# A change to a kernel

A Trainium2 kernel in Tile. Each change is traced through the code before it is run; then its result is given, and at the end why.

## The inputs

From the reference program:

~~~python
D_MODEL = 1024
BATCH = 1
SEQ = 1024
DEPTH = 1
FOX_HEADS = 8
FOX_HEAD_DIM = 128
FOX_WIDTH = FOX_HEADS * FOX_HEAD_DIM
FOX_BLOCK = 128
GDN_HEADS = 8
GDN_HEAD_K = 128
GDN_HEAD_V = 128
GDN_K_WIDTH = GDN_HEADS * GDN_HEAD_K
GDN_V_WIDTH = GDN_HEADS * GDN_HEAD_V
GDN_CONV = 4
GDN_CONV_CH = 2 * GDN_K_WIDTH + GDN_V_WIDTH
GDN_CHUNK = 64
D_FF = 2816
FFN_CONV = 3
EPS = 1e-6
IN_SIZES = (FOX_WIDTH, FOX_WIDTH, FOX_WIDTH, FOX_HEADS,
            GDN_K_WIDTH, GDN_K_WIDTH, GDN_V_WIDTH, GDN_HEADS, GDN_HEADS, GDN_V_WIDTH,
            D_MODEL, D_MODEL)
D_IN = sum(IN_SIZES)
kernel_name = "fox_gdn_parallel_hybrid_convffn"
_drawn_inputs = setup_inputs
def setup_inputs(seed: int = 0) -> dict:
    key = jax.random.key(seed)
    ks = jax.random.split(key, 20)
    L, D = DEPTH, D_MODEL
    nrm = jax.random.normal
    x = nrm(ks[0], (BATCH, SEQ, D), jnp.float32)
    norm_mix = 1.0 + 0.05 * nrm(ks[1], (L, D), jnp.float32)
    w_in = nrm(ks[2], (L, D, D_IN), jnp.float32) * D ** -0.5
    fox_f_bias = 3.0 + 0.5 * nrm(ks[3], (L, FOX_HEADS), jnp.float32)
    gdn_conv_w = nrm(ks[4], (L, GDN_CONV, GDN_CONV_CH), jnp.float32) * GDN_CONV ** -0.5
    gdn_a_log = jnp.log(jax.random.uniform(ks[5], (L, GDN_HEADS), jnp.float32, 1.0, 16.0))
    dt = jnp.exp(jax.random.uniform(ks[6], (L, GDN_HEADS), jnp.float32, math.log(1e-3), math.log(1e-1)))
    gdn_dt_bias = dt + jnp.log(-jnp.expm1(-dt))
    gdn_norm = 1.0 + 0.05 * nrm(ks[7], (L, GDN_HEAD_V), jnp.float32)
    w_branch_fox = nrm(ks[8], (L, FOX_WIDTH, D), jnp.float32) * FOX_WIDTH ** -0.5
    w_branch_gdn = nrm(ks[9], (L, GDN_V_WIDTH, D), jnp.float32) * GDN_V_WIDTH ** -0.5
    w_out = nrm(ks[10], (L, D, D), jnp.float32) * D ** -0.5
    norm_ffn = 1.0 + 0.05 * nrm(ks[11], (L, D), jnp.float32)
    w_up = nrm(ks[12], (L, D, 2 * D_FF), jnp.float32) * D ** -0.5
    ffn_conv_w = nrm(ks[13], (L, FFN_CONV, 2 * D_FF), jnp.float32) * FFN_CONV ** -0.5
    w_down = nrm(ks[14], (L, D_FF, D), jnp.float32) * D_FF ** -0.5
    norm_final = 1.0 + 0.05 * nrm(ks[15], (D,), jnp.float32)
    return {"x": x, "norm_mix": norm_mix, "w_in": w_in, "fox_f_bias": fox_f_bias,
            "gdn_conv_w": gdn_conv_w, "gdn_a_log": gdn_a_log, "gdn_dt_bias": gdn_dt_bias,
            "gdn_norm": gdn_norm, "w_branch_fox": w_branch_fox, "w_branch_gdn": w_branch_gdn,
            "w_out": w_out, "norm_ffn": norm_ffn, "w_up": w_up, "ffn_conv_w": ffn_conv_w,
            "w_down": w_down, "norm_final": norm_final}
def setup_inputs(seed=0):
    import zlib
    import numpy as np
    out = dict(_drawn_inputs(seed))
    spreads = {}
    factors = {'gdn_norm': 3.276}
    for name, (base, spread) in spreads.items():
        noise = np.random.default_rng([zlib.crc32(name.encode()), seed]).standard_normal(out[name].shape)
        drawn = base * np.exp(spread * noise) if base else spread * noise
        out[name] = __import__('jax').numpy.asarray(drawn.astype(out[name].dtype))
    for name, factor in factors.items():
        out[name] = (out[name] * factor).astype(out[name].dtype)
    return out
~~~

## The kernel

This version passes the check below. Parts that the changes do not touch are left out, as marked.

~~~python
from contextlib import ExitStack
import numpy as np
import concourse.bass as bass
import concourse.tile as tile
from concourse import mybir
from concourse.masks import make_identity
F32 = mybir.dt.float32
F32R = mybir.dt.float32r
AF = mybir.ActivationFunctionType
ALU = mybir.AluOpType
AX = mybir.AxisListType
PSUM = bass.MemoryType.PSUM
DRAM = bass.MemoryType.DRAM
P = 128
S = 1024
D = 1024
KD = D // P
NT = S // P
H = 8
NB = S // P
FF = 2816
KF = FF // P
EPS = 1e-6
NEG = -1e30
NVG = 4
VGW = 262
QSCALE = 128.0 ** -0.5
def take(gen, n):
    for _ in range(n):
        if next(gen, DONE) is DONE:
            return False
    return True
def run(gen):
    while True:
        try:
            next(gen)
        except StopIteration as e:
            return e.value
def finish(gen):
    for _ in gen:
        pass
DONE = object()
class Block:
    def __init__(self, tc, a, out, dbg=None):
        self.tc, self.nc, self.a, self.out, self.dbg = tc, tc.nc, a, out, dbg or {}
    def dump(self, name, ap):
        if name in self.dbg:
            self.nc.sync.dma_start(self.dbg[name], ap)
    def split(self, hi, lo, src, lo_eng=None):
        nc = self.nc
        nc.scalar.copy(hi, src)
        (lo_eng or nc.vector).tensor_tensor(lo, src, hi.bitcast(F32), ALU.subtract)
    def operand(self, src, lo_eng=None):
        oh = self.wt.tile([P, 512], F32R, tag="oh", bufs=4, name="oh")
        ol = self.wt.tile([P, 512], F32R, tag="ol", bufs=4, name="ol")
        self.split(oh, ol, src, lo_eng or self.nc.gpsimd)
        return oh, ol
    def wload(self, src):
        wr = self.st.tile([P, 1024], F32, tag="wr", bufs=3, name="wr")
        self.nc.sync.dma_start(wr, src)
        return wr
    def wsplit(self, src, lo_eng=None):
        wr = self.wload(src)
        return [self.operand(wr[:, 512 * i:512 * (i + 1)], lo_eng) for i in range(2)]
    def dense(self, src, ah, al):
        nc = self.nc
        w = self.wsplit(src)
        ps = self.mm.tile([P, 1024], F32, tag="mm2", bufs=2, name="mm")
        for k in range(KD):
            w_h, w_l = (t[:, (k % 4) * P:(k % 4 + 1) * P] for t in w[k // 4])
            for lhs, act, first, last in ((w_h, ah, True, False), (w_h, al, False, False), (w_l, ah, False, True)):
                for j in range(2):
                    sl = slice(j * 512, (j + 1) * 512)
                    nc.tensor.matmul(ps[:, sl], lhs, act[:, k, sl],
                                     start=(first and k == 0), stop=(last and k == KD - 1))
                    yield
        return ps
    def block_product(self, ps, w, b, first):
        (w_h, w_l), (b_h, b_l) = w, b
        for k in range(4):
            sl = slice(k * P, (k + 1) * P)
            for i, (lhs, rhs) in enumerate(((w_h, b_h), (w_h, b_l), (w_l, b_h))):
                self.nc.tensor.matmul(ps, lhs[:, sl], rhs[:, k, :], start=(first and k == 0 and i == 0),
                                      stop=(k == 3 and i == 2), skip_group_check=True)
                yield
    def bank(self):
        return self.mm.tile([P, 512], F32, tag="mm", bufs=6, name="mm")
    def strassen_lead(self, job, blk):
        w1 = self.wload(job[0])
        b, a = self.bank(), self.bank()
        yield from self.block_product(a, self.operand(w1[:, 0:512]), blk["11"], True)
        yield from self.block_product(b, self.operand(w1[:, 512:1024]), blk["21"], True)
        return b, a
    def strassen(self, jobs, blk, lead=(), pace=1):
        nc, sx = self.nc, self.sx
        v, g = nc.vector, nc.gpsimd
        product, bank = self.block_product, self.bank
        def comb(x, y, op):
            t = sx.tile([P, 512], F32, tag="ws", bufs=4, name="ws")
            v.tensor_tensor(t, x, y, op)
            return t
        def operands(i, job):
            w1, w2 = self.wload(job[0]), self.wload(job[1])
            a11, a12, a21, a22 = w1[:, 0:512], w1[:, 512:1024], w2[:, 0:512], w2[:, 512:1024]
            if i >= len(lead):
                yield self.operand(a11)
                yield self.operand(a12)
            s1 = comb(a21, a22, ALU.add)
            s2 = comb(s1, a11, ALU.subtract)
            s3 = comb(a11, a21, ALU.subtract)
            s4 = comb(a12, s2, ALU.subtract)
            for t in (s1, s2, s3, s4):
                yield self.operand(t)
            yield self.operand(a22)
        def lookahead(n):
            queue = []
            for i, job in enumerate(jobs):
                for o in operands(i, job):
                    queue.append(o)
                    if len(queue) > n:
                        yield queue.pop(0)
            yield from queue
        def temp(tag):
            return sx.tile([P, 512], F32, tag=tag, bufs=1, name=tag)
        left, right = slice(0, 512), slice(512, 1024)
        ops = lookahead(2)
        rest = []
        def advance():
            n = pace
            while n and rest:
                if next(rest[0], DONE) is DONE:
                    rest.pop(0)
                else:
                    n -= 1
        for i, (_, _, done) in enumerate(jobs):
            c1 = sx.tile([P, S], F32, tag="c", bufs=self.nc_, name="c1")
            if i < len(lead):
                b, a = lead[i]
            else:
                b, a = bank(), bank()
                yield from product(a, next(ops), blk["11"], True)
            p1 = temp("x1")
            nc.scalar.copy(p1, a)
            advance()
            if i >= len(lead):
                yield from product(b, next(ops), blk["21"], True)
            v.tensor_tensor(c1[:, left], b, p1, ALU.add)
            advance()
            c = bank()
            yield from product(c, next(ops), blk["t1"], True)
            advance()
            yield from product(a, next(ops), blk["t2"], False)
            u = temp("x2")
            nc.scalar.copy(u, a)
            c2 = sx.tile([P, S], F32, tag="c", bufs=self.nc_, name="c2")
            u5 = temp("x3")
            v.tensor_tensor(u5, c, u, ALU.add)
            advance()
            d, e = bank(), bank()
            yield from product(d, next(ops), blk["t3"], True)
            v.tensor_tensor(c2[:, right], d, u5, ALU.add)
            advance()
            yield from product(e, next(ops), blk["22"], True)
            v.tensor_tensor(c1[:, right], e, u5, ALU.add)
            rest.append(done(0, c1))
            advance()
            yield from product(d, next(ops), blk["t4"], False)
            v.tensor_tensor(c2[:, left], d, u, ALU.add)
            rest.append(done(1, c2))
            advance()
        for r in rest:
            finish(r)
    def blocks(self, pool, names):
        return {n: tuple(pool.tile([P, 4, 512], F32R, name=f"b{n}{x}") for x in "hl") for n in names}
    def block_sums(self, blk, x12, x22, sl, pool):
        v, g = self.nc.vector, self.nc.gpsimd
        def temp():
            return pool.tile([P, 4, P], F32, tag="tt", bufs=3, name="tt")
        def put(n, t):
            self.split(blk[n][0][:, :, sl], blk[n][1][:, :, sl], t, g)
        def part(n, i):
            return blk[n][i][:, :, sl].bitcast(F32)
        t1 = temp()
        v.tensor_tensor(t1, x12, part("11", 0), ALU.subtract)
        v.tensor_tensor(t1, t1, part("11", 1), ALU.subtract)
        t2 = temp()
        v.tensor_tensor(t2, x22, t1, ALU.subtract)
        put("t2", t2)
        put("t1", t1)
        t3 = temp()
        v.tensor_tensor(t3, x22, x12, ALU.subtract)
        put("t3", t3)
        t4 = temp()
        v.tensor_tensor(t4, part("21", 0), t2, ALU.subtract)
        v.tensor_tensor(t4, t4, part("21", 1), ALU.add)
        put("t4", t4)
    def small(self):
        return self.ms.tile([P, 512], F32, tag="ms", bufs=self.nms, name="ms")
    def rsqrt(self, out, x, mul, add):
        nc = self.nc
        nc.gpsimd.tensor_scalar(out, x, float(mul), float(add), op0=ALU.mult, op1=ALU.add)
        n = out.shape[-1]
        nh = self.nhalf[:, 0:1]
        if len(out.shape) == 3:
            nh = nh.unsqueeze(2).to_broadcast([out.shape[0], out.shape[1], n])
        elif n > 1:
            nh = nh.to_broadcast([out.shape[0], n])
        nc.gpsimd.tensor_tensor(out, out, nh, ALU.pow)
    def run(self):
        tc = self.tc
        def pool(stack, name, **kw):
            return stack.enter_context(tc.tile_pool(name=name, bufs=1, reuse_waits="tile", **kw))
        with ExitStack() as ctx:
            self.cp = ctx.enter_context(tc.tile_pool(name="const", bufs=1))
            self.dr = ctx.enter_context(tc.tile_pool(name="scratch", bufs=1, space=DRAM))
            self.constants()
            ctx.enter_context(tc.manual_schedule(engines={mybir.EngineType.PE}))
            psum, left, right = ExitStack(), ExitStack(), ExitStack()
            def banks(n, mm=False):
                psum.close()
                self.ms = pool(psum, "ps_ms", space=PSUM)
                self.nms = n
                if mm:
                    self.mm = pool(psum, "ps_mm", space=PSUM)
            banks(8)
            blk = self.blocks(pool(right, "hn", side="right"), ("11", "21", "22"))
            blk = self.head_in(blk, right)
            banks(2, True)
            self.st = pool(right, "stream", side="right")
            self.wt = pool(right, "weights", side="right")
            self.sx = pool(right, "sums", side="right")
            self.nc_ = 2
            self.project(blk, lambda: pool(left, "fox_in"))
            right.close()
            banks(3)
            self.st = pool(ctx, "stream2", side="right")
            so, sc = ExitStack(), ExitStack()
            self.so = pool(so, "so", side="right")
            self.mix(pool(left, "fox"), pool(sc, "scan", side="right"))
            sc.close()
            left.close()
            self.wt = pool(ctx, "weights2")
            banks(4, True)
            self.z = []
            for half in (1, 0):
                zs = ExitStack() if half == 0 else left
                zp = pool(zs, f"z{half}")
                self.z.insert(0, [zp.tile([P, 512], F32, name=f"z{half}{e}") for e in range(KD)])
            self.merge(so)
            banks(2, True)
            blk = self.blocks(pool(right, "hn2", side="right"), ("11", "21", "22"))
            jobs, lead = self.mix_out(blk, zs, lambda: pool(left, "hn2t"))
            self.sx = pool(left, "sums2")
            self.nc_ = 3
            self.ffn_up(pool(left, "up"), jobs, blk, lead)
            left.close()
            right.close()
            psum.close()
            self.mm = pool(psum, "ps_mm3", space=PSUM)
            self.ffn_down()
            psum.close()
    def constants(self):
        nc, a, cp = self.nc, self.a, self.cp
        self.ident = cp.tile([P, P], F32, name="ident")
        make_identity(nc, self.ident)
        self.ones = cp.tile([P, P], F32, name="ones")
        nc.gpsimd.memset(self.ones, 1.0)
        self.tri = cp.tile([P, P], F32, name="tri")
# ... lines 269 to 271 left out
        self.nhalf = cp.tile([P, 1], F32, name="nhalf")
        nc.gpsimd.memset(self.nhalf, -0.5)
        def load(name, shape, src):
            t = cp.tile(shape, F32, name=name)
            nc.scalar.dma_start(t, src)
            return t
# ... lines 278 to 286 left out
    def norm_rows(self, xt, pool, tag):
        nc = self.nc
        xn = pool.tile([P, D], F32, tag=tag + "n", bufs=2, name="nxn")
        ss = pool.tile([P, 1], F32, tag=tag + "s", bufs=2, name="nss")
        nc.scalar.activation(xn, xt, AF.Square, accum_out=ss)
        rs = pool.tile([P, 1], F32, tag=tag + "r", bufs=2, name="nrs")
        self.rsqrt(rs, ss, 1.0 / D, EPS)
        nc.vector.tensor_scalar(xn, xt, rs, None, op0=ALU.mult)
        return xn
    def head_in(self, blk, right):
        tc, nc, a = self.tc, self.nc, self.a
        self.vd = self.dr.tile([S, D], F32, name="vd")
        self.sm = self.cp.tile([P, NT, 24], F32, name="sm")
        with tc.tile_pool(name="hin", bufs=1) as pool, ExitStack() as px:
            xp = px.enter_context(tc.tile_pool(name="xin", bufs=1))
            blk = dict(blk, **self.blocks(pool, ("12",)))
            def part(k, t):
                hi, lo = blk[f"{k // 4 + 1}{t // 4 + 1}"]
                sl = slice(t % 4 * P, (t % 4 + 1) * P)
                return hi[:, k % 4, sl], lo[:, k % 4, sl]
            def wgroup(g, eng):
                wh = pool.tile([P, KD * VGW], F32R, tag="vwh", bufs=2, name="vwh")
                wl = pool.tile([P, KD * VGW], F32R, tag="vwl", bufs=2, name="vwl")
                for q in range(4):
                    sl = slice(q * 2 * VGW, (q + 1) * 2 * VGW)
                    wr = pool.tile([P, 2 * VGW], F32, tag="vwr", bufs=4, name="vwr")
                    nc.sync.dma_start(wr, a["w_tok"][g][:, sl])
                    self.split(wh[:, sl], wl[:, sl], wr, eng)
                return wh, wl
            def rows(g, t, wh, wl):
                ps = self.small()
                o = ps[:, 0:VGW]
                for k in range(KD):
                    w_h, w_l = wh[:, k * VGW:(k + 1) * VGW], wl[:, k * VGW:(k + 1) * VGW]
                    hi, lo = part(k, t)
                    nc.tensor.matmul(o, hi, w_h, start=(k == 0), stop=False)
                    nc.tensor.matmul(o, hi, w_l, start=False, stop=False)
                    nc.tensor.matmul(o, lo, w_h, start=False, stop=(k == KD - 1))
                ev = pool.tile([P, VGW], F32, tag="vev", bufs=3, name="vev")
                nc.scalar.copy(ev, o)
                lo = 0
                if g == 0:
                    nc.vector.tensor_copy(self.sm[:, t, :], ev[:, 0:24])
                    lo = 24
                c0 = g * VGW + lo - 24
                nc.sync.dma_start(self.vd[t * P:(t + 1) * P, c0:c0 + VGW - lo], ev[:, lo:VGW])
            def columns(xn, t):
                tsl = slice(t % 4 * P, (t % 4 + 1) * P)
                for g in range(2):
                    ps = self.small()
                    for j in range(4):
                        k = 4 * g + j
                        nc.tensor.transpose(ps[:, j * P:(j + 1) * P], xn[:, k * P:(k + 1) * P], self.ident)
                    tmp = xp.tile([P, 4, P], F32, tag="xt", bufs=2, name="ntmp")
                    nc.vector.tensor_tensor(tmp, ps.rearrange("p (k t) -> p k t", k=4),
                                            self.nm[:, 4 * g:4 * g + 4].unsqueeze(2).to_broadcast([P, 4, P]), ALU.mult)
                    hi, lo = blk[f"{g + 1}{t // 4 + 1}"]
                    self.split(hi[:, :, tsl], lo[:, :, tsl], tmp)
            def whole(n, sl):
                t = pool.tile([P, 4, P], F32, tag="tw", bufs=2, name="tw")
                hi, lo = blk[n]
                nc.gpsimd.tensor_tensor(t, hi[:, :, sl].bitcast(F32), lo[:, :, sl].bitcast(F32), ALU.add)
                return t
            for t in range(NT):
                xt = xp.tile([P, D], F32, tag="x", bufs=3, name="xt")
# ... lines 352 to 359 left out
            blk.update(self.blocks(right.enter_context(tc.tile_pool(name="hnt", bufs=1, side="right", reuse_waits="tile")),
# ... lines 361 to 371 left out
    def scalars(self):
        tc, nc = self.tc, self.nc
        cp = self.cp
        def tl(name, h=H):
            return cp.tile([P, h, NT], F32, name=name)
        sm = self.sm
        def col(i):
            return sm[:, :, 8 * i:8 * i + 8].rearrange("p t h -> p h t")
        def bc(x, h=H):
            return x.unsqueeze(2).to_broadcast([P, h, NT])
# ... lines 382 to 384 left out
        self.rows_d = self.dr.tile([2 * H * NT, P], F32, name="rows")
        with tc.tile_pool(name="scal", bufs=1) as pool:
            def tw(name):
                return pool.tile([P, 2 * H, NT], F32, name=name)
# ... lines 389 to 401 left out
            coef = pool.tile([P, 2 * H], F32, name="coef")
# ... lines 403 to 435 left out
            rT = pool.tile([P, P], F32, name="rT")
# ... lines 437 to 440 left out
    def row(self, pool, i, tag, bufs, tiles=slice(0, NT)):
        r = pool.tile([P, (tiles.stop - tiles.start) * P], F32, tag=tag, bufs=bufs, name=tag)
        self.nc.sync.dma_start(
            r, self.rows_d[i * NT + tiles.start:i * NT + tiles.stop, :].rearrange("t c -> (t c)").partition_broadcast(P))
        return r
    def project(self, blk, fox_pool):
        tc, nc, a = self.tc, self.nc, self.a
        dr, cp = self.dr, self.cp
        def spill(name, n=H):
            return [dr.tile([P, S], F32, name=f"{name}{h}") for h in range(n)]
# ... lines 451 to 454 left out
        rk, self.rq, self.brk, self.brk2, self.kbn = (
            cp.tile([P, H, NB], F32, name=n) for n in ("rk", "rq", "brk", "brk2", "kbn"))
        gs = ExitStack()
        pool = gs.enter_context(tc.tile_pool(name="gin", bufs=1, reuse_waits="tile"))
        halves = (slice(0, 512), slice(512, 1024))
        def tanh_half(src, sl, pool, tag):
            th = pool.tile([P, 512], F32, tag=tag, bufs=2 if tag == "th" else 4, name="th")
            nc.scalar.activation(th, src[:, sl], AF.Tanh, scale=0.5)
            return th
        def conv(i, h):
            def gen(_, c):
                w = self.cw[:, i * H + h]
                r = pool.tile([P, S], F32, tag="r", bufs=4, name="r")
                nc.scalar.activation(r, c, AF.Copy, scale=w[:, 3:4])
                yield
                for s in (1, 2, 3):
                    nc.vector.scalar_tensor_tensor(r[:, s:], c[:, :S - s], w[:, 3 - s:4 - s], r[:, s:],
                                                   op0=ALU.mult, op1=ALU.add)
                    yield
                th = [tanh_half(r, sl, pool, "th") for sl in halves]
                yield
                for t, sl in zip(th, halves):
                    nc.vector.scalar_tensor_tensor(r[:, sl], t, 1.0, r[:, sl], op0=ALU.add, op1=ALU.mult)
                tiles[i, h] = r
                if i == 2:
                    queue.append(products(h))
            return gen
        def spilled(dst):
            def gen(_, c):
                nc.sync.dma_start(dst, c)
                yield
            return gen
        def gate(e):
            def gen(_, c):
                nc.scalar.activation(c, c, AF.Tanh, scale=0.5)
                nc.sync.dma_start(self.gt_d[e], c)
                yield
            return gen
        def gz(h):
            def gen(_, c):
                th = [tanh_half(c, sl, self.sx, "ws") for sl in halves]
                yield
                for t, sl in zip(th, halves):
                    nc.vector.scalar_tensor_tensor(c[:, sl], t, 1.0, c[:, sl], op0=ALU.add, op1=ALU.mult)
                nc.sync.dma_start(self.gz_d[h], c)
            return gen
        def products(h):
# ... lines 502 to 504 left out
            def tok(src, g, dst, ssum):
# ... lines 506 to 509 left out
                if dst is not None:
                    t = pool.tile([P, 512], F32, tag="sp", bufs=4, name="sp")
                    nc.scalar.copy(t, ps)
                    nc.sync.dma_start(dst[h][:, halves[g]], t)
                if ssum is not None:
                    sq = pool.tile([P, P], F32, tag="sq", bufs=1, name="sq")
# ... lines 516 to 519 left out
            def decayed(g):
                eg = pool.tile([P, 512], F32, tag="eg", bufs=2, name="eg")
                nc.scalar.activation(eg, gr[g], AF.Exp)
                nc.gpsimd.tensor_tensor(eg, qT[:, halves[g]], eg, ALU.mult)
                nc.sync.dma_start(self.qd_d[h][:, halves[g]], eg)
            def decay(g):
                t = gr[g].rearrange("p (n c) -> p n c", n=4)
                nc.gpsimd.affine_select(out=t, in_=t, compare_op=ALU.is_ge, fill=NEG, base=0,
                                        pattern=[[0, 4], [1, P]], channel_multiplier=-1)
                for n in range(4):
                    nc.scalar.activation(t[:, n], t[:, n], AF.Exp, bias=self.ngc[:, h, 4 * g + n:4 * g + n + 1])
            def inner(src, dst):
                for g in range(2):
                    ps = self.small()
                    for j in range(4):
                        sl = slice((4 * g + j) * P, (4 * g + j + 1) * P)
                        nc.tensor.matmul(ps[:, j * P:(j + 1) * P], kT[:, sl], src[:, sl], start=True, stop=True)
                    t = pool.tile([P, 512], F32, tag="sp", bufs=4, name="sp")
                    nc.vector.tensor_tensor(t, ps, gr[g], ALU.mult)
                    nc.sync.dma_start(dst[h][:, halves[g]], t)
                    yield
            sums = [pool.tile([P, NB], F32, tag="ssum", bufs=2, name="ssum") for _ in range(2)]
# ... lines 542 to 558 left out
            yield
            yield from inner(kT, self.at_d)
            self.rsqrt(rk[:, h], sums[1], 1.0, 4 * EPS)
        def factors():
            v = nc.vector
            v.tensor_scalar(self.rq, self.rq, QSCALE, None, op0=ALU.mult)
            v.tensor_tensor(self.brk, self.beta, rk, ALU.mult)
            v.tensor_tensor(self.brk2, self.brk, rk, ALU.mult)
            v.scalar_tensor_tensor(self.kbn, self.brk2, -1.0, self.egc, op0=ALU.mult, op1=ALU.mult)
            v.tensor_scalar(self.brk, self.brk, 0.5, None, op0=ALU.mult)
        tiles, queue = {}, []
        chunks = [(a["w_gdn"][i * H + h], conv(i, h)) for h in range(H) for i in range(3)]
        for h in range(H):
            chunks += [(a["w_fox"][h], spilled(self.q_d[h])), (a["w_fox"][H + h], spilled(self.k_d[h]))]
        chunks += [(a["w_gate"][e], gate(e)) for e in range(2 * KD)]
        chunks += [(a["w_gz"][h], gz(h)) for h in range(H)]
        jobs = [(w1, w2, lambda i, c, d=(d1, d2): d[i](i, c))
                for (w1, d1), (w2, d2) in zip(chunks[::2], chunks[1::2])]
        heads, wait, inv, fox, left = 0, 50, None, None, len(jobs) * 84
        with ExitStack() as ix:
            for i, _ in enumerate(self.strassen(jobs, blk, pace=2)):
                left -= 1
                if heads < H:
                    if not queue:
                        wait = 50
                    elif wait:
                        wait -= 1
                    elif next(queue[0], DONE) is DONE:
                        queue.pop(0)
                        heads += 1
                        wait = 50
                    else:
                        wait = 7
                elif inv is None:
                    gs.close()
                    factors()
                    inv = self.inverse(ix.enter_context(tc.tile_pool(name="inv", bufs=1, reuse_waits="tile")))
                elif fox is None:
                    if i % 20 == 19 and not take(inv, 1):
                        ix.close()
                        fox = self.fox_first(fox_pool())
                elif left < 130 and left % 20 == 0:
                    take(fox, 1)
            finish(fox)
        self.dump("at0", self.at_d[0])
        self.dump("aq0", self.aq_d[0])
# ... lines 605 to 609 left out
    def inverse(self, ip):
        tc, nc, dr = self.tc, self.nc, self.dr
        Q = 64
        nt = ip.tile([P, Q, Q], F32, name="invn")
        y = ip.tile([P, Q, Q], F32, name="invy")
        br = ip.tile([P, Q], F32, name="invb")
        brt = ip.tile([Q, P], F32, name="invbt")
        self.br_d = dr.tile([Q, P], F32, name="brd")
        self.y_d = dr.tile([P, Q, Q], F32, name="yd")
        self.x_d = dr.tile([Q, Q, Q], F32, name="xd")
        self.brh = self.cp.tile([Q, H, NB], F32, name="brh")
# ... lines 621 to 643 left out
        for m in range(Q - 1):
            n, w = m + 1, Q - 1 - m
            cuts = (0, n) if n * w <= 512 else (0, n // 2, n)
            for i0, i1 in zip(cuts, cuts[1:]):
                tmp = ip.tile([P, 528], F32, tag="invt", bufs=1, name="invt")
# ... lines 649 to 661 left out
    def fox_raw(self, src):
        t = self.st.tile([P, S], F32, tag="wr", bufs=3, name="raw")
        self.nc.sync.dma_start(t, src)
        return t
    def fox_values(self, h):
        vr = self.st.tile([P, NT, P], F32, tag="wr", bufs=3, name="vr")
        self.nc.sync.dma_start(vr, self.vd[:, h * P:(h + 1) * P].rearrange("(t p) d -> p t d", p=P))
        return vr
    def fox_bias(self, h):
        nc = self.nc
        nc.sync.dma_start(self.cr, self.rows_d[(H + h) * NT:(H + h + 1) * NT, :].rearrange("t c -> (t c)")
                          .partition_broadcast(P))
        nc.gpsimd.affine_select(out=self.cd.rearrange("p (n c) -> p n c", n=NT),
                                in_=self.cr.rearrange("p (n c) -> p n c", n=NT),
                                compare_op=ALU.is_ge, fill=NEG, base=0, pattern=[[0, NT], [-1, P]],
                                channel_multiplier=1)
    def fox_query(self, q):
        self.nc.scalar.activation(self.qh, q, AF.Copy, scale=QSCALE)
        self.nc.vector.scalar_tensor_tensor(self.ql, q, QSCALE, self.qh.bitcast(F32), op0=ALU.mult, op1=ALU.subtract)
    def fox_first(self, pool):
        self.qh, self.ql, self.kh, self.kl = (pool.tile([P, S], F32R, name=n) for n in ("qh", "ql", "kh", "kl"))
        self.cr, self.cd = (pool.tile([P, S], F32, name=n) for n in ("cr", "cd"))
        self.vh, self.vl = (pool.tile([P, NT, P], F32R, name=n) for n in ("vh", "vl"))
        self.vf = pool.tile([P, 2, P], F32, name="vf")
# ... lines 686 to 694 left out
    def fox(self, pool):
        nc, a = self.nc, self.a
        if True:
            qh, ql, kh, kl, cr, cd, vh, vl, vf = (
                self.qh, self.ql, self.kh, self.kl, self.cr, self.cd, self.vh, self.vl, self.vf)
            def probs(t, pts):
# ... lines 701 to 703 left out
                p = pool.tile([P, n], F32, tag=f"p{t}", name=f"p{t}")
                mx = pool.tile([P, 4], F32, tag="mx", bufs=4, name="mx")
# ... lines 706 to 721 left out
                mm = pool.tile([P, 2], F32, tag="mm", bufs=4, name="mm")
# ... lines 723 to 727 left out
            def attend(h, half, pts):
                yps = self.ms.tile([P, 512], F32, tag="ya", bufs=1, name="ya")
                last = 4 * half + 3
                queue = []
                def product():
                    j, off, ops = queue.pop(0)
                    for i, (v, p) in enumerate(ops):
                        nc.tensor.matmul(yps[:, off:], v, p[:, off:] if j < last else p,
                                         start=(j == 0 and i == 0), stop=(j == last))
                for j in range(last + 1):
# ... lines 738 to 743 left out
                    if j < last:
                        ph = pool.tile([P, 512], F32R, tag="ph", bufs=3, name="ph")
                        pl = pool.tile([P, 512], F32R, tag="pl", bufs=3, name="pl")
                        self.split(ph[:, off:], pl[:, off:], tp[:, off:])
                        queue.append((j, off, ((vh[:, j, :], ph), (vh[:, j, :], pl), (vl[:, j, :], ph))))
                    else:
                        pf = pool.tile([P, P], F32, tag="pf", bufs=2, name="pf")
# ... lines 751 to 758 left out
                ye = pool.tile([P, 512], F32, tag="ye", bufs=1, name="ye")
# ... lines 760 to 782 left out
    def mix(self, fp, pool):
        tc, nc, a = self.tc, self.nc, self.a
        Q = 64
        self.yf_d, self.yg_d = ([self.dr.tile([P, S], F32, name=f"{n}{h}") for h in range(H)] for n in ("yfd", "ygd"))
        if True:
            def view(t):
                return t.rearrange("p (n c) -> p n c", n=NB)
            def prep(h):
                def ld(tag, src, bufs=3):
                    t = pool.tile([P, NB, P], F32, tag=tag, bufs=bufs, name=tag)
                    nc.sync.dma_start(t, view(src))
                    return t
                at = pool.tile([Q, NB, Q], F32, tag="sat", bufs=1, name="sat")
                nc.sync.dma_start(at, view(self.at_d[h])[0:Q, :, Q:P])
                x11 = pool.tile([Q, NB, Q], F32, tag="sx1", bufs=1, name="sx1")
                nc.sync.dma_start(x11, self.x_d[h * NB:(h + 1) * NB].rearrange("n m j -> m n j"))
                x22 = pool.tile([Q, NB, Q], F32, tag="sx2", bufs=1, name="sx2")
                y22 = self.y_d[Q + h * NB:Q + (h + 1) * NB].rearrange("n i c -> i n c")
                nc.sync.dma_start(x22, y22)
                xt = pool.tile([P, NB, P], F32, tag="sxt", bufs=3, name="sxt")
# ... lines 803 to 810 left out
                def bc(x, n=P):
                    return x[:, h, :].unsqueeze(2).to_broadcast([x.shape[0], NB, n])
# ... lines 813 to 818 left out
                u1 = pool.tile([Q, NB, Q], F32, tag="su1", bufs=1, name="su1")
# ... lines 820 to 828 left out
            def scan(h):
                xt, kt, kT, vb, aq, qd = ready.pop(h)
                o = self.so.tile([P, NB, P], F32, tag="so", bufs=3, name="so")
                sumo = self.so.tile([P, NB], F32, tag="sumo", bufs=3, name="sumo")
                st = None
                for n in range(NB):
                    us = self.ms.tile([P, 512], F32, tag="us", bufs=2, name="us")
                    r = vb[:, n, :]
                    if n:
                        nc.tensor.matmul(us[:, 0:P], kT[:, n, :], st, start=True, stop=True)
                        r = pool.tile([P, P], F32, tag="sr", bufs=4, name="sr")
# ... lines 840 to 843 left out
                    u = pool.tile([P, P], F32, tag="su", bufs=4, name="su")
                    nc.scalar.copy(u, us[:, P:2 * P])
                    op = self.ms.tile([P, 512], F32, tag="op", bufs=2, name="op")
# ... lines 847 to 849 left out
                    if n < NB - 1:
                        nc.tensor.matmul(us[:, 2 * P:3 * P], kt[:, n, :], u, start=True, stop=True)
                        s2 = pool.tile([P, P], F32, tag="ss", bufs=6, name="ss")
# ... lines 853 to 860 left out
                    jk = pool.tile([P, P], F32, tag="sjk", bufs=1, name="sjk")
# ... lines 862 to 864 left out
            def columns(h):
                o, sumo = outs.pop(h)
                gz = self.so.tile([P, S], F32, tag="sgz", bufs=1, name="sgz")
# ... lines 868 to 870 left out
                rs = self.so.tile([P, NB], F32, tag="srs", bufs=2, name="srs")
# ... lines 872 to 877 left out
                for g in range(2):
# ... lines 879 to 881 left out
                    y = self.so.tile([P, 512], F32, tag="yge", bufs=2, name="yge")
# ... lines 883 to 919 left out
    def merge(self, so):
        tc, nc, a = self.tc, self.nc, self.a
        with tc.tile_pool(name="br", bufs=1, reuse_waits="tile") as pool:
            def operands(br):
                parts = {}
                def get(k):
                    if k not in parts:
                        r = self.st.tile([P, S], F32, tag="wr", bufs=3, name="yr")
                        nc.sync.dma_start(r, (self.yf_d, self.yg_d)[br][k])
                        parts[k] = tuple(pool.tile([P, S], F32R, tag=n, bufs=KD + 1, name=n) for n in ("bh", "bl"))
                        self.split(*parts[k], r)
                    return parts[k]
                class Part:
                    def __init__(self, i):
                        self.i = i
                    def __getitem__(self, key):
                        return get(key[1])[self.i][:, key[2]]
                return Part(0), Part(1)
            for br in range(2):
                bh, bl = operands(br)
                for e in range(KD):
                    g = pool.tile([P, S], F32, tag="g", bufs=2, name="g")
# ... lines 942 to 956 left out
    def rows_product(self, ps, k, nk, w, yh, yl):
        nc = self.nc
        for i, o in enumerate(ps):
            tsl = slice(i * P, (i + 1) * P)
            for lhs, part, first, last in ((yh, 0, True, False), (yh, 1, False, False), (yl, 0, False, True)):
                for j in range(2):
                    nc.tensor.matmul(o[j], lhs[:, tsl], w[j][part],
                                     start=(first and k == 0), stop=(last and k == nk - 1))
            yield
    def mix_out(self, blk, z0, t_pool):
        tc, nc, a = self.tc, self.nc, self.a
        self.h_d = [self.dr.tile([P, D], F32, name=f"hd{t}") for t in range(NT)]
        halves = (slice(0, 512), slice(512, 1024))
        with tc.tile_pool(name="mo", bufs=1, side="right", reuse_waits="tile") as pool:
            def products(t0, n, ps):
                for k in range(KD):
                    w = self.wsplit(a["w_out"][k], nc.vector)
                    yh = pool.tile([P, 3 * P], F32R, tag="yh", bufs=2, name="yh")
                    yl = pool.tile([P, 3 * P], F32R, tag="yl", bufs=2, name="yl")
                    for c0, c1, src in ((t0, min(t0 + n, 4), self.z[0]), (max(t0, 4), t0 + n, self.z[1])):
                        if c0 < c1:
                            sl, zl = slice((c0 - t0) * P, (c1 - t0) * P), slice(c0 % 4 * P, (c0 % 4 + c1 - c0) * P)
                            self.split(yh[:, sl], yl[:, sl], src[k][:, zl])
                    yield from self.rows_product(ps, k, KD, w, yh, yl)
            def xload(t):
                xt = pool.tile([P, D], F32, tag="xr", bufs=3, name="xr")
                nc.sync.dma_start(xt, a["x"][t * P:(t + 1) * P, :])
                return xt
            def transposed(xn, g):
                ps = self.small()
                for j in range(4):
                    k = 4 * g + j
                    nc.tensor.transpose(ps[:, j * P:(j + 1) * P], xn[:, k * P:(k + 1) * P], self.ident)
                tmp = pool.tile([P, 4, P], F32, tag="nt", bufs=2, name="ntmp")
                nc.vector.tensor_tensor(tmp, ps.rearrange("p (k t) -> p k t", k=4),
                                        self.nf[:, 4 * g:4 * g + 4].unsqueeze(2).to_broadcast([P, 4, P]), ALU.mult)
                return tmp
            def rows(t, ps, ht):
                for j, sl in enumerate(halves):
                    nc.vector.scalar_tensor_tensor(ht[:, sl], ps[j], 0.5, ht[:, sl], op0=ALU.mult, op1=ALU.add)
                nc.sync.dma_start(self.h_d[t], ht)
                xn = self.norm_rows(ht, pool, "h")
                tsl = slice(t % 4 * P, (t % 4 + 1) * P)
                def put(n, tmp):
                    self.split(blk[n][0][:, :, tsl], blk[n][1][:, :, tsl], tmp)
                def steps():
                    if t < 4:
                        for g in range(2):
                            put(("11", "21")[g], transposed(xn, g))
                            yield
                    else:
                        x12, x22 = transposed(xn, 0), transposed(xn, 1)
                        yield
                        put("22", x22)
                        self.block_sums(blk, x12, x22, tsl, pool)
                        yield
                return steps()
            rest = []
            for t0, n in ((0, 3), (3, 3), (6, 2)):
                ps = [[self.bank() for _ in range(2)] for _ in range(n)]
                xs = [xload(t0 + i) for i in range(n)]
                for i, _ in enumerate(products(t0, n, ps)):
                    if i >= 3 and i % 2 and rest:
                        if next(rest[0], DONE) is DONE:
                            rest.pop(0)
                for r in rest:
                    finish(r)
                if t0 == 3:
                    z0.close()
                    blk.update(self.blocks(t_pool(), ("t1", "t2", "t3", "t4")))
                rest = [rows(t0 + i, ps[i], xs[i]) for i in range(n)]
            jobs = [(a["w_up"][2 * f], a["w_up"][2 * f + 1]) for f in range(KF)]
            lead = []
            def ahead():
                for f in range(3):
                    lead.append((yield from self.strassen_lead(jobs[f], blk)))
            first = ahead()
            take(first, 30)
            for r in rest:
                take(r, 1)
                take(first, 10)
                finish(r)
            finish(first)
            return jobs, lead
    def ffn_up(self, pool, jobs, blk, lead):
        nc = self.nc
        fw = self.fw
        self.hid_d = [[self.dr.tile([P, 512], F32, name=f"hid{k}_{j}") for k in range(KF)] for j in range(2)]
        def done(f):
            acc = []
            def conv(i, c):
                w = fw[:, 2 * f + i]
                t = pool.tile([P, S], F32, tag="fa", bufs=4, name="fa")
                acc.append(t)
                nc.scalar.activation(t, c, AF.Copy, scale=w[:, 2:3])
                yield
                for s in (1, 2):
                    nc.vector.scalar_tensor_tensor(t[:, s:], c[:, :S - s], w[:, 2 - s:3 - s], t[:, s:],
                                                   op0=ALU.mult, op1=ALU.add)
                    yield
                if i == 0:
                    nc.scalar.activation(t, t, AF.Silu)
                else:
                    nc.vector.tensor_tensor(t, acc[0], t, ALU.mult)
                    for j in range(2):
                        nc.sync.dma_start(self.hid_d[j][f], t[:, j * 512:(j + 1) * 512])
            return conv
        finish(self.strassen([(*job, done(f)) for f, job in enumerate(jobs)], blk, lead))
    def ffn_down(self):
        tc, nc, a = self.tc, self.nc, self.a
        with tc.tile_pool(name="down", bufs=1, reuse_waits="tile") as pool:
            nfin = pool.tile([P, D], F32, name="nfin")
            nc.scalar.dma_start(nfin, a["norm_final"].partition_broadcast(P))
            for t0 in (0, 4):
                ps = [[self.mm.tile([P, 512], F32, tag="mm", bufs=8, name="mm") for _ in range(2)] for _ in range(4)]
                for k in range(KF):
                    w = self.wsplit(a["w_down"][k])
                    hr = pool.tile([P, 512], F32, tag="hr", bufs=4, name="hr")
                    nc.sync.dma_start(hr, self.hid_d[t0 // 4][k])
                    yh = pool.tile([P, 512], F32R, tag="yh", bufs=3, name="yh")
                    yl = pool.tile([P, 512], F32R, tag="yl", bufs=3, name="yl")
                    self.split(yh, yl, hr)
                    finish(self.rows_product(ps, k, KF, w, yh, yl))
                for i in range(4):
                    t = t0 + i
                    ht = pool.tile([P, D], F32, tag="ht", bufs=4, name="ht")
# ... lines 1083 to 1086 left out
                    sq = pool.tile([P, D], F32, tag="osq", bufs=1, name="osq")
                    ss = pool.tile([P, 1], F32, tag="oss", bufs=2, name="oss")
                    nc.scalar.activation(sq, ht, AF.Square, accum_out=ss)
                    rs = pool.tile([P, 1], F32, tag="ors", bufs=2, name="ors")
                    self.rsqrt(rs, ss, 1.0 / D, EPS)
                    ot = pool.tile([P, D], F32, tag="ot", bufs=2, name="ot")
# ... lines 1093 to 1099 left out
    def chunks(m):
        k, n = m.shape[0] // P, m.shape[1] // P
        return m.reshape(k, P, n, P).transpose(2, 1, 0, 3).reshape(n, P, k * P)
# ... lines 1103 to 1128 left out
def kernel(**inputs):
# ... lines 1130 to 1133 left out
    for name, v in layout(inputs).items():
        arrays[f"in_{name}_dram"] = v
        aps[name] = nc.dram_tensor(f"in_{name}_dram", v.shape, mybir.dt.from_np(v.dtype), kind="ExternalInput").ap()
    out = nc.dram_tensor("out_0_dram", (S, D), F32, kind="ExternalOutput").ap()
# ... lines 1138 to 1142 left out
~~~

## The check

Each version is built for the chip and then run in the instruction-level simulator with its race detector on. The run must end, and the outputs must be finite and agree with the reference within bounds. A version can fail by a data race, a semaphore race, a deadlock, NaN or inf, wrong values, a read of memory that it has not written, or a refusal by the build. The simulator fills memory that was never written with NaN and refuses most reads of bytes that still belong to an earlier tile. Tile gives a tile its slot at its first write; tiles of one tag take their slots in the order in which the code first writes them, while other ready work may be reordered; a deadlock over slots is found when the kernel is built. The race detector takes semaphore waits and drains, with what follows from them, as order. Queue order serves between TensorE's matmuls and transposes, except in the row-tile case below; on another engine it does not order a compute instruction's write after an earlier compute instruction's read, whatever the distance. It also counts as data races, when nothing orders them, two engines on one PSUM bank and 32-partition quadrant, reads included; two matmuls from different row tiles of one tiling mode into one bank and quadrant; and two Pool instructions in which different Q7 cores both read or both write the same 16 partitions, the cores being counted from each operand's start partition. A wait on an engine's compute instruction covers its earlier compute instructions. Most reads of SBUF or PSUM bytes last written under another tensor's name are refused, padding included.

## Change 1, to the kernel above

~~~diff
--- before.py
+++ after.py
@@ -85,12 +85,14 @@
                 yield
     def bank(self):
         return self.mm.tile([P, 512], F32, tag="mm", bufs=6, name="mm")
-    def strassen_lead(self, job, blk):
-        w1 = self.wload(job[0])
-        b, a = self.bank(), self.bank()
-        yield from self.block_product(a, self.operand(w1[:, 0:512]), blk["11"], True)
-        yield from self.block_product(b, self.operand(w1[:, 512:1024]), blk["21"], True)
-        return b, a
+    def strassen_lead(self, jobs, blk):
+        banks = [self.bank() for _ in range(2 * len(jobs))]
+        lead = list(zip(banks, banks[len(jobs):]))
+        for job, (b, a) in zip(jobs, lead):
+            w1 = self.wload(job[0])
+            yield from self.block_product(a, self.operand(w1[:, 0:512]), blk["11"], True)
+            yield from self.block_product(b, self.operand(w1[:, 512:1024]), blk["21"], True)
+        return lead
     def strassen(self, jobs, blk, lead=(), pace=1):
         nc, sx = self.nc, self.sx
         v, g = nc.vector, nc.gpsimd
@@ -109,9 +111,8 @@
             s2 = comb(s1, a11, ALU.subtract)
             s3 = comb(a11, a21, ALU.subtract)
             s4 = comb(a12, s2, ALU.subtract)
-            for t in (s1, s2, s3, s4):
+            for t in (s3, s1, s2, a22, s4):
                 yield self.operand(t)
-            yield self.operand(a22)
         def lookahead(n):
             queue = []
             for i, job in enumerate(jobs):
@@ -146,27 +147,30 @@
                 yield from product(b, next(ops), blk["21"], True)
             v.tensor_tensor(c1[:, left], b, p1, ALU.add)
             advance()
+            d = bank()
+            yield from product(d, next(ops), blk["t3"], True)
+            p7 = temp("x1")
+            nc.scalar.copy(p7, d)
+            advance()
             c = bank()
             yield from product(c, next(ops), blk["t1"], True)
             advance()
             yield from product(a, next(ops), blk["t2"], False)
             u = temp("x2")
             nc.scalar.copy(u, a)
-            c2 = sx.tile([P, S], F32, tag="c", bufs=self.nc_, name="c2")
             u5 = temp("x3")
             v.tensor_tensor(u5, c, u, ALU.add)
-            advance()
-            d, e = bank(), bank()
-            yield from product(d, next(ops), blk["t3"], True)
-            v.tensor_tensor(c2[:, right], d, u5, ALU.add)
-            advance()
-            yield from product(e, next(ops), blk["22"], True)
-            v.tensor_tensor(c1[:, right], e, u5, ALU.add)
-            rest.append(done(0, c1))
+            c2 = sx.tile([P, S], F32, tag="c", bufs=self.nc_, name="c2")
+            v.tensor_tensor(c2[:, right], p7, u5, ALU.add)
             advance()
             yield from product(d, next(ops), blk["t4"], False)
             v.tensor_tensor(c2[:, left], d, u, ALU.add)
             rest.append(done(1, c2))
+            advance()
+            e = bank()
+            yield from product(e, next(ops), blk["22"], True)
+            v.tensor_tensor(c1[:, right], e, u5, ALU.add)
+            rest.append(done(0, c1))
             advance()
         for r in rest:
             finish(r)
@@ -476,7 +480,7 @@
                 for t, sl in zip(th, halves):
                     nc.vector.scalar_tensor_tensor(r[:, sl], t, 1.0, r[:, sl], op0=ALU.add, op1=ALU.mult)
                 tiles[i, h] = r
-                if i == 2:
+                if all((j, h) in tiles for j in range(3)):
                     queue.append(products(h))
             return gen
         def spilled(dst):
@@ -574,19 +578,19 @@
         chunks += [(a["w_gz"][h], gz(h)) for h in range(H)]
         jobs = [(w1, w2, lambda i, c, d=(d1, d2): d[i](i, c))
                 for (w1, d1), (w2, d2) in zip(chunks[::2], chunks[1::2])]
-        heads, wait, inv, fox, left = 0, 50, None, None, len(jobs) * 84
+        heads, wait, inv, fox, left = 0, 36, None, None, len(jobs) * 84
         with ExitStack() as ix:
-            for i, _ in enumerate(self.strassen(jobs, blk, pace=2)):
+            for i, _ in enumerate(self.strassen(jobs, blk, pace=3)):
                 left -= 1
                 if heads < H:
                     if not queue:
-                        wait = 50
+                        wait = 36
                     elif wait:
                         wait -= 1
                     elif next(queue[0], DONE) is DONE:
                         queue.pop(0)
                         heads += 1
-                        wait = 50
+                        wait = 36
                     else:
                         wait = 7
                 elif inv is None:
@@ -1026,28 +1030,23 @@
                     blk.update(self.blocks(t_pool(), ("t1", "t2", "t3", "t4")))
                 rest = [rows(t0 + i, ps[i], xs[i]) for i in range(n)]
             jobs = [(a["w_up"][2 * f], a["w_up"][2 * f + 1]) for f in range(KF)]
-            lead = []
-            def ahead():
-                for f in range(3):
-                    lead.append((yield from self.strassen_lead(jobs[f], blk)))
-            first = ahead()
-            take(first, 30)
+            first = self.strassen_lead(jobs[:2], blk)
+            take(first, 16)
             for r in rest:
                 take(r, 1)
-                take(first, 10)
+                take(first, 8)
                 finish(r)
-            finish(first)
+            lead = run(first)
             return jobs, lead
     def ffn_up(self, pool, jobs, blk, lead):
         nc = self.nc
         fw = self.fw
         self.hid_d = [[self.dr.tile([P, 512], F32, name=f"hid{k}_{j}") for k in range(KF)] for j in range(2)]
         def done(f):
-            acc = []
+            acc = {}
             def conv(i, c):
                 w = fw[:, 2 * f + i]
-                t = pool.tile([P, S], F32, tag="fa", bufs=4, name="fa")
-                acc.append(t)
+                t = acc[i] = pool.tile([P, S], F32, tag="fa", bufs=4, name="fa")
                 nc.scalar.activation(t, c, AF.Copy, scale=w[:, 2:3])
                 yield
                 for s in (1, 2):
@@ -1056,8 +1055,7 @@
                     yield
                 if i == 0:
                     nc.scalar.activation(t, t, AF.Silu)
-                else:
-                    nc.vector.tensor_tensor(t, acc[0], t, ALU.mult)
+                    nc.vector.tensor_tensor(t, t, acc[1], ALU.mult)
                     for j in range(2):
                         nc.sync.dma_start(self.hid_d[j][f], t[:, j * 512:(j + 1) * 512])
             return conv
~~~

### Trace

1. The hunks in order.
 - `strassen_lead`: takes a list of jobs, takes all its banks first (tag `mm`, 6 slots) and returns (b, a) pairs.
 - `operands`: yield order becomes s3, s1, s2, a22, s4 (tags `oh`/`ol`, 4 each; `ws`, 4; `wr`, 3).
 - `strassen` body: the t3 product into `d` moves forward, a copy `p7` uses tag `x1` (1 slot), `c2` is written before `c1[right]`, and `done(1)` is queued before `done(0)`.
 - `conv`: the test for queueing `products(h)`.
 - `project`: wait 36, pace 3.
 - `mix_out`: two leads, `take` counts 16 and 8, `lead = run(first)`.
 - `ffn_up`: `acc` is a dict, and the multiply and the DMAs move to `i == 0`.

2. Are operands paired with the right blocks? The body consumes "11", "21", "t3", "t1", "t2", "t4", "22". The generator yields a11, a12, s3, s1, s2, a22, s4. The old pairs were s1·t1, s2·t2, s3·t3, s4·22, a22·t4, and every pair is kept. For lead jobs a11 and a12 are skipped by `if i >= len(lead)`, and the body skips the same two `next(ops)` calls.

3. Are the sums equal? `c2[right]` = p7 + u5, with p7 copied from `d` after t3 and before t4. `c2[left]` = d + u after `product(d, ..., blk["t4"], False)`, and `c1[right]` = e + u5. These are the old formulas. The continuation of `d` has start=False. The Trainium skill states that a first-flagged matmul clears bits only in its own bank and quadrants; the `c` product between lies in another bank, so `d`'s bits stay set and t4 adds. The ACT read of `d` precedes the t4 write through Tile's dependency.

4. Does `x1` with one slot clash? p1 is written by ACT and read by `v.tensor_tensor(c1[:, left], b, p1, ALU.add)`. p7's first write follows in code and waits for that read. p7 is read by `c2[right]`; the next job's p1 waits for that. Each wait points to earlier code and none points back, provided that `c1` obtains its slot (step 6).

5. Banks. A non-lead job first-writes a, b, d, c, e. At c the live ones are a, d, c, and b at most; e comes after a and c are consumed, so six slots serve. Leads: `banks` has four tiles, zip gives (bk0, bk2) and (bk1, bk3), all distinct, first-written bk2, bk0, bk3, bk1. Job 0 adds d and c, six in all. Then e0 uses a freed slot.
 Would strict rotation break job 1? The ninth tile, c of job 1, would land on slot 2, held by a of job 1 until t2, which PE runs later. But in the passing code the seventh bank, c of job 0, would likewise land on a of job 0, live until its own t2; that build would have locked. Slots therefore come from whichever is free, and at c of job 1 the slots of b1, e0, d0, c0 are all freed or being freed by earlier reads.

6. Project, `c` with two slots, pace 3. A conv takes five counted steps: ACT, three DVE, tanh. Job 0: the advance after `done(1)` issues ACT, s1, s2 of c2; the next issues s3, tanh, the ending, and ACT of c1. In job 1 the advance after p1 issues s1, s2, s3 of c1. Then `c1[left]` of job 1 is written: both old tiles' reads are already in the code. `spilled` and `gate` finish their reads in one step each, and `gz` in two `next` calls of one advance. The last job, a `gz` pair, is drained by its own last two advances.

7. Tag `r`, four slots, with a new first-write order: (1,0), (0,0), (0,1), (2,0), then (2,1) fifth. The fifth needs a release by `products(0)`. Yields are 84 per job. The conv of (2,0) ends at the job 2 advance at yield 192, and products start about 228. The fifth write is issued at 240, where before it was also 240 with products from about 230. If it stalls, job 3's `c1[left]` stalls and, through p7, the t4 product at yield 312 is the first PE work held; the old code's stall point was also 312, since its `c2[right]` held `d`. That leaves about eleven steps.
 For head 1, the conv of (1,1) ends at 276 and products start near 345, 36 yields after head 0 has finished. The seventh and eighth writes at 324 and 336 can hold PE at about 396. Formerly head 1 started near 361 against the same 396, so the new order has more room. The pattern repeats every 252 yields, six convs and two heads. Lines of `products` are left out, so its step count is not known exactly.

8. Is `products(h)` queued once, with all three tiles? `all((j, h) in tiles for j in range(3))` becomes true only at the last of the three. For head 1, (2,1) ends before (1,1), and the test defers the queueing correctly. Heads enter in order 0 to 7. `gs.close()` follows all eight heads, hence all convs, so no later step writes `gin` tiles. Inversion starts earlier, so `fox` is set with more room; `left` still counts 7·12 = 84 per job.

9. `ws`: the four combs of the next job are made when its first product asks for operand index 2. By then s4's split and, in the `gz` jobs, all four tanh tiles with their readers are emitted. `oh`/`ol`: the popped operand plus two queued makes three of four slots. `wr`: w2's last reader a22 comes earlier than before, and s4 was computed before it.

10. `mix_out`: the lead generator gives 48 yields; 16 + 8 + 8 = 32 are taken, so it is not exhausted before `run(first)` and the return value is kept. `run` inside a method names the module function, which returns `e.value`. It reads blocks "11" and "21" only, complete once rows 0 to 3 were finished, at the latest by `for r in rest: finish(r)` in the t0 = 6 round. The t0 = 6 group holds four banks, so bk2 and bk0 fit the other two; bk3 and bk1 wait for reads already issued by `rows(...)`.

11. `ffn_up`, three `c` slots, pace 1. The conv of c2 runs ACT, s1, s2 over three advances and that of c1 over the next three: job 1's advances 2, 3, 4. Job 1's `c1` takes the third slot, and `c2[right]` comes after advance 4, when c1 of job 0 is fully read. `acc[1]` is filled before `i == 0` reaches its end because `done(1)` stands first in `rest`. The product silu(t0)·acc[1] equals the old one. `fa` has four slots and at most two jobs' tiles are live.

12. Weighing: no value, slot or order fault follows from the printed lines. The riskiest access is p7 in the single `x1` slot, tied to `c1[left]`; it closes because old `c` readers are issued before that write, and for the `r` stall because products start well before the held PE position. A slot deadlock in the hidden steps of `products` is the remaining risk. The forecast is a pass.

Verdict before the run: it passes the check (chance of passing: 83 in 100).

### Result

The version passed the check.

## Why change 1 passed

A near version deadlocked:

~~~text
DeadlockException: Deadlock detected!
Tile mm_14140 (needed by I-14145, InstMatmult from kernel.py::83) is waiting for a slot of tag 'mm' (without tag= or offset=, a tile's tag is its name) of pool 'ps_mm' (bufs=6); all of that tag's slots are held by mm_13873, mm_13908, mm_13909, mm_13992, mm_13993, mm_14101.
Tile oh_14191 (needed by I-14193, InstTensorCopy from kernel.py::51) is waiting for a slot of tag 'oh' (without tag= or offset=, a tile's tag is its name) of pool 'weights2' (bufs=4); all of that tag's slots are held by oh_14118, oh_14122, oh_14141, oh_14157.
[cut]
~~~

From that version to this one:

~~~diff
--- before.py
+++ after.py
@@ -86,10 +86,12 @@
     def bank(self):
         return self.mm.tile([P, 512], F32, tag="mm", bufs=6, name="mm")
-    def strassen_lead(self, job, blk):
-        w1 = self.wload(job[0])
-        b, a = self.bank(), self.bank()
-        yield from self.block_product(a, self.operand(w1[:, 0:512]), blk["11"], True)
-        yield from self.block_product(b, self.operand(w1[:, 512:1024]), blk["21"], True)
-        return b, a
+    def strassen_lead(self, jobs, blk):
+        banks = [self.bank() for _ in range(2 * len(jobs))]
+        lead = list(zip(banks, banks[len(jobs):]))
+        for job, (b, a) in zip(jobs, lead):
+            w1 = self.wload(job[0])
+            yield from self.block_product(a, self.operand(w1[:, 0:512]), blk["11"], True)
+            yield from self.block_product(b, self.operand(w1[:, 512:1024]), blk["21"], True)
+        return lead
     def strassen(self, jobs, blk, lead=(), pace=1):
         nc, sx = self.nc, self.sx
@@ -1029,15 +1031,11 @@
                 rest = [rows(t0 + i, ps[i], xs[i]) for i in range(n)]
             jobs = [(a["w_up"][2 * f], a["w_up"][2 * f + 1]) for f in range(KF)]
-            lead = []
-            def ahead():
-                for f in range(3):
-                    lead.append((yield from self.strassen_lead(jobs[f], blk)))
-            first = ahead()
-            take(first, 30)
+            first = self.strassen_lead(jobs[:2], blk)
+            take(first, 16)
             for r in rest:
                 take(r, 1)
-                take(first, 10)
+                take(first, 8)
                 finish(r)
-            finish(first)
+            lead = run(first)
             return jobs, lead
     def ffn_up(self, pool, jobs, blk, lead):
~~~

It could most easily have broken on the six `mm` banks at the start of `ffn_up`. The reordered body writes `d` (t3) and then `c` (t1) before t2 finishes lead `a`.

With `jobs[:2]` the leads hold b0, a0, b1, a1. Adding d0 and c0 makes six, even if b0 is not yet released. The t2 product and the copy to `u` then release a0, the read by `u5` releases c0, and e0 finds a slot.

The near version took three leads (`for f in range(3)`), so all six slots were held. Reading b0 into `c1[:, left]` frees one, which d0 takes. c0 then needs a slot, while a0 can be released only after t2, which the code issues after c0's product. That is a cycle. The message fits: `mm_14140` waits and six are held. Likely these are a0 (`mm_13873`), b1/a1, b2/a2 (the two adjacent pairs) and d0 (`mm_14101`). The `oh` line likely follows from it.

The kernel before the change also had three leads, but there c0 took b0's slot and t2 freed a0 before `d` was written. The rule is from the code and message: a tag's live tiles, counted at first write, cannot exceed `bufs=6`. The near build yields no program, so nothing reaches a chip.

The trace in hindsight. The forecast was right. Step 5 decided it: "Job 0 adds d and c, six in all" is the right count. Step 12 ranked p7 in `x1` above it as the riskiest.

Step 7 is false in three places. "the old code's stall point was also 312": t4 was the seventh product there, so it starts at 252 + 72 = 324. "against the same 396": likewise 336 + 72 = 408. For the fifth write head 0 therefore has less room than before (312 − 228 = 84 against 324 − 230 = 94), and head 1 still has more than its old 408 − 361 = 47. Third, "The seventh and eighth writes at 324 and 336 can hold PE at about 396" is not head 1's limit: with four `r` slots, writes five to seven take the three that head 0 frees, and only the eighth needs head 1. That write keeps only `c1` of job 3 held, so it stalls `c2[right]` of job 4, while t4 there waits only for the copy p7. The first PE work held is then t2 of job 5, at 420 + 48 = 468, behind p1 in `x1`.

Step 7 rested on the left-out lines of `products`. The pass settles its `r` doubt for this build only.

To carry over. When accumulators are reordered so that a new one is first written before an older one is released, recount the tag's live tiles at that point, including those prefetched for later jobs.
